# A change to a kernel

A Trainium2 kernel in Tile. Each change is traced through the code before it is run; then its result is given, and at the end why.

## The inputs

From the reference program:

~~~python
D_MODEL = 1024
BATCH = 1
SEQ = 256
DEPTH = 1
CHUNK = 64
SB_BLOCK = 128
SB_HEADS = 8
SB_HEAD_DIM = 64
SB_WIDTH = SB_HEADS * SB_HEAD_DIM
RET_HEADS = 8
RET_QK_DIM = 64
RET_V_DIM = 128
RET_QK_WIDTH = RET_HEADS * RET_QK_DIM
RET_V_WIDTH = RET_HEADS * RET_V_DIM
IN_COLS = 3 * SB_WIDTH + 2 * RET_QK_WIDTH + 2 * RET_V_WIDTH
N_BRANCHES = 2
ROPE_BASE = 10000.0
N_GROUPS = 4
EXPERTS_PER_GROUP = 4
N_EXPERTS = N_GROUPS * EXPERTS_PER_GROUP
TOP_K_IN_GROUP = 2
D_FF_EXPERT = 512
EPS = 1e-6
DEPTH_2 = 2
CTX_LEN = 256
GRID_W = 64
HEAD_DIM = 64
N_MOD = 9
D_FF = 2816
NEG_INF = -1e30
NA_HEADS = 4
NA_WIN_H_MAX = 8
NA_WIN_W = 16
NA_QCB = 16
NA_KCB = 32
NA_WIDTH = NA_HEADS * HEAD_DIM
POOL_WINDOWS = (2, 4, 8, 16)
POOL_GROUPS = 4
POOL_WIDTH = 256
POOL_GC = POOL_WIDTH // POOL_GROUPS
GQA_Q_HEADS = 8
GQA_KV_HEADS = 2
GQA_GROUP = GQA_Q_HEADS // GQA_KV_HEADS
GQA_QB = 128
GQA_Q_WIDTH = GQA_Q_HEADS * HEAD_DIM
GQA_KV_WIDTH = GQA_KV_HEADS * HEAD_DIM
ROPE_THETA = 10000.0
def setup_inputs(seed=0):
    out = dict(first_inputs(seed))
    for name, value in second_inputs(seed + 1).items():
        if name != "x":
            out[name + "_2"] = value
    return out
def setup_inputs(seed=0):
    import zlib
    import numpy as np
    out = dict(_drawn_inputs(seed))
    spreads = {}
    factors = {'b_gate': 4.472,
     'ret_norm_g': 8.0,
     'b_group_router': 8.0,
     'b_expert_router': 4.138,
     'norm_final_g': 2.752,
     'na_rpb_2': 21.489,
     'q_norm_g_2': 8.0,
     'k_norm_g_2': 8.0,
     'norm_ffn_g': 2.675}
    for name, (base, spread) in spreads.items():
        noise = np.random.default_rng([zlib.crc32(name.encode()), seed]).standard_normal(out[name].shape)
        drawn = base * np.exp(spread * noise) if base else spread * noise
        out[name] = __import__('jax').numpy.asarray(drawn.astype(out[name].dtype))
    for name, factor in factors.items():
        out[name] = (out[name] * factor).astype(out[name].dtype)
    return out
~~~

## The kernel

This version passes the check below. Parts that the changes do not touch are left out, as marked.

~~~python
from contextlib import ExitStack
import numpy as np
import concourse.bass as bass
import concourse.tile as tile
from concourse import mybir
F32 = mybir.dt.float32
F32R = mybir.dt.float32r
I32 = mybir.dt.int32
AF = mybir.ActivationFunctionType
ALU = mybir.AluOpType
AX = mybir.AxisListType
PSUM = bass.MemoryType.PSUM
D = 1024
KD = 8
S = 256
T2 = 512
EPS = 1e-6
# ... lines 18 to 27 left out
def shape_constants():
# ... lines 29 to 33 left out
    ones = np.ones((128, 128), f4)
# ... lines 35 to 67 left out
    for h in range(8):
        lg = np.log1p(-(2.0 ** (-5.0 - h)))
        s_, t_ = p[:, None], p[None, :]
        same = (s_ // 64) == (t_ // 64)
# ... lines 72 to 75 left out
    pc = np.zeros((128, 2, 256), f4)
    for j in range(2):
        for m in range(128):
            w = (2, 4, 8, 16)[j * 2 + m // 64]
            lo = np.clip(t - w // 2, 0, 256)
            hi = np.clip(t - w // 2 + w, 0, 256)
# ... lines 82 to 84 left out
    c0 = np.clip(qc - 8, 0, 48)
# ... lines 86 to 92 left out
    before = (p[:, None] < p[None, :]).astype(f4)
# ... lines 94 to 101 left out
    slot = np.tile(np.arange(64, dtype=f4), (128, 1))
# ... lines 103 to 109 left out
def vec_rows(inputs):
    rows = []
# ... lines 112 to 116 left out
    return np.ascontiguousarray(np.concatenate(rows, axis=0))
class Stop(Exception):
    pass
def body(tc, I, out, probe=None):
# ... lines 121 to 126 left out
    for _ in main:
        for _ in range(n):
            if next(side, None) is None:
                break
    for _ in side:
        pass
class Builder:
    def __init__(self, tc, I, out, ctx, probe):
        self.tc, self.I, self.out, self.ctx, self.probe = tc, I, out, ctx, probe
        self.nc = tc.nc
        self.const = self.pool("const", 1)
        self.raw = self.pool("raw", 3)
        self.scr = self.pool("scr", 7)
        self.ps = self.pool("ps", 1, space=PSUM)
        self.raw_more, self.raw_loop, self.raw_n = None, None, 0
    def pool(self, name, bufs, **k):
        return self.ctx.enter_context(self.tc.tile_pool(name=name, bufs=bufs, **k))
    def sub(self, name, bufs):
        return self.tc.tile_pool(name=name, bufs=bufs, reuse_waits="tile")
    def mm(self, name="mm"):
        return self.ps.tile([128, 512], F32, tag="mm", name=name, bufs=4)
    def a2(self, name="a2"):
        return self.ps.tile([128, 2, 512], F32, tag="a2", name=name, bufs=2)
    def s512(self, name="sc"):
        return self.scr.tile([128, 512], F32, tag="s", name=name)
    def small(self, shape, name, dt=F32):
        return self.scr.tile(shape, dt, tag="sm_" + name, name=name, bufs=2)
    def dump(self, name, ap):
        if self.probe and name == self.probe[0]:
            self.nc.sync.dma_start(self.probe[1], ap)
            raise Stop
# ... lines 158 to 164 left out
        return p.tile([128, 2048], F32, tag="raw", name="raw")
# ... lines 166 to 169 left out
    def rows(self, w, r0, k, c0, cols):
        return self.load(w[r0:r0 + 128 * k, c0:c0 + cols].rearrange("(k p) c -> p k c", p=128), k, cols)
# ... lines 172 to 179 left out
    def split_a(self, hi, lo, src):
        self.nc.scalar.activation(hi, src, AF.Copy)
        self.nc.vector.tensor_tensor(lo, src, hi.bitcast(F32), ALU.subtract)
# ... lines 183 to 185 left out
        mm = self.nc.tensor.matmul
# ... lines 187 to 193 left out
    def proj(self, w, r0, k, c0, ntile, act, n, cons):
        for c in range(0, ntile, 2):
            v = self.rows(w, r0, k, c0 + c * 128, 256)
            for i in range(2):
# ... lines 198 to 201 left out
                yield True
    def rsqrt(self, v, n, name):
        V = self.nc.vector
        sh = self.small([128, n], name + "_i", I32)
        V.tensor_scalar(sh, v.bitcast(I32), 1, None, ALU.logical_shift_right)
        y = self.small([128, n], name + "_y", I32)
        V.tensor_scalar(y, sh, -1.0, float(0x5F3759DF), ALU.mult, ALU.add)
        y = y.bitcast(F32)
        a = self.small([128, n], f"{name}_a")
        for it in range(3):
            V.tensor_tensor(a, y, y, ALU.mult)
            V.tensor_tensor(a, a, v, ALU.mult)
            V.tensor_scalar(a, a, -0.5, 1.5, ALU.mult, ALU.add)
            V.tensor_tensor(y, y, a, ALU.mult)
        return y
    def sumsq(self, v, ss, col, scale=None):
        nc = self.nc
        acc = None
        for j in range(KD):
            sq = self.s512("sq")[:, :S]
            hs = self.h[:, j, v * S:(v + 1) * S]
            if scale is None:
                nc.scalar.activation(sq, hs, AF.Square)
            else:
                nc.scalar.activation(sq, hs, AF.Square, scale=scale(j))
            if acc is None:
                acc = sq
            else:
                a2 = self.s512("sqa")[:, :S]
                nc.vector.tensor_tensor(a2, acc, sq, ALU.add)
                acc = a2
        for t in range(2):
            nc.tensor.matmul(ss[:, col + t:col + t + 1], acc[:, t * 128:(t + 1) * 128], self.ones[:, 0:1],
                             start=True, stop=True)
    def spread(self, r, name):
        n = r.shape[-1]
        rb = self.mm(name)
        for t in range(n):
            self.nc.tensor.transpose(rb[:, t * 128:(t + 1) * 128], r[:, t:t + 1].to_broadcast([128, 128]),
                                     self.ident)
        return rb[:, :n * 128]
    def rstd(self, v, name):
        ss = self.mm("ss")
        self.sumsq(v, ss, 0)
        m = self.small([128, 2], "nv")
        self.nc.vector.tensor_scalar(m, ss[:, :2], 1.0 / D, EPS, ALU.mult, ALU.add)
        return self.rsqrt(m, 2, "nr")
    def apply(self, v, rb, A, B, full=None):
        nc = self.nc
        sl = slice(v * S, (v + 1) * S)
        for j in range(KD):
            t = full[:, j, :] if full is not None else self.s512("xt")[:, :S]
            nc.vector.scalar_tensor_tensor(t, self.h[:, j, sl], A(j), rb, ALU.mult, ALU.mult)
            hi, lo = self.xH[:, j, sl], self.xL[:, j, sl]
            if full is not None:
                continue
            if B is None:
                self.split_a(hi, lo, t)
            else:
                nc.scalar.activation(hi, t, AF.Identity, bias=B(j))
                nc.vector.scalar_tensor_tensor(lo, t, B(j), hi.bitcast(F32), ALU.add, ALU.subtract)
    def norm2(self, l, n, v):
        rb = self.spread(self.rstd(v, "n2"), "rb")
        self.apply(v, rb, lambda j: self.amod[:, l, n, j, v:v + 1],
                   lambda j: self.mods[:, l, 3 * n * 8 + j, v:v + 1])
    def setup(self):
        nc, I = self.nc, self.I
        C = self.const
        sqc = C.tile([128, 896], F32, name="sqc")
        nc.scalar.dma_start(sqc[:, :256], I["k_sq"][:, :256])
        nc.gpsimd.dma_start(sqc[:, 256:], I["k_sq"][:, 256:])
        self.ident, self.ones, self.tri, self.perm1, self.perm2, self.flip, self.before = (
            sqc[:, i * 128:(i + 1) * 128] for i in range(7))
        self.h = C.tile([128, KD, T2], F32, name="h")
        self.xH = C.tile([128, KD, T2], F32R, name="xH")
        self.xL = C.tile([128, KD, T2], F32R, name="xL")
        self.load_tokens(I["x"], 0)
        self.vectors()
        k = C.tile([128, 136], F32, name="ksmall")
        nc.gpsimd.dma_start(k, I["k_small"])
        self.nam, self.bl2, self.rank4 = k[:, :64], k[:, 64:66], k[:, 66:70]
        self.sel2, self.slot = k[:, 70:72], k[:, 72:136]
        self.sT = C.tile([128, KD, 32], F32, name="sT")
# ... lines 285 to 290 stand in the diff
    def load_tokens(self, src, c0):
        nc = self.nc
        for t in range(2):
            for q in range(2):
                xt = self.s512("xt")
                nc.sync.dma_start(xt, src[0, t * 128:(t + 1) * 128, q * 512:(q + 1) * 512])
                p = self.mm("xp")
                for j in range(4):
                    nc.tensor.transpose(p[:, j * 128:(j + 1) * 128], xt[:, j * 128:(j + 1) * 128], self.ident)
                nc.vector.tensor_copy(self.h[:, q * 4:q * 4 + 4, c0 + t * 128:c0 + (t + 1) * 128],
                                      p.rearrange("p (j t) -> p j t", j=4))
    def vectors(self):
        nc, I, C = self.nc, self.I, self.const
        rows = self.s512("vrows")[:, :128]
        nc.scalar.dma_start(rows, I["vec_rows"])
        brow = self.s512("brow")[:72, :256].rearrange("p (l c) -> p l c", l=2)
        nc.scalar.dma_start(brow, I["b_ada_2"].rearrange("l (r c) -> r l c", c=128))
        self.voff, pos = {}, 0
        for name, n in VECS:
            self.voff[name] = pos
            pos += n
        self.vT = C.tile([128, 128], F32, name="vT")
        p = self.mm("vp")
        nc.tensor.transpose(p[:, :128], rows, self.ident)
        nc.vector.tensor_copy(self.vT, p[:, :128])
        self.bT = C.tile([128, 2, 72], F32, name="bT")
        p = self.mm("bp")
        for l in range(2):
            nc.tensor.transpose(p[:, l * 72:(l + 1) * 72], brow[:, l, :], self.ident[:72, :72])
        nc.vector.tensor_copy(self.bT, p[:, :144].rearrange("p (l j) -> p l j", l=2))
    def vec(self, name, j, n=1):
        o = self.voff[name] + j
        return self.vT[:, o:o + n]
    def ada(self, l, c):
        nc = self.nc
        ps = self.mm("ada_ps")
        for kh in range(2):
            w = self.rows(self.I["w_ada_2"][l], kh * 512, 4, c * 512, 512)
            for g in range(4):
                nc.tensor.matmul(ps[g * 32:(g + 1) * 32, :], self.sT[:, kh * 4 + g, :], w[:, g, :],
                                 start=(kh == 0), stop=(kh == 1))
        sb = self.s512("ada_s")
        nc.vector.tensor_copy(sb, ps)
        pt = self.mm("ada_t")
        for q in range(4):
            nc.tensor.matmul(pt[:, q * 2:q * 2 + 2], sb[:, q * 128:(q + 1) * 128], self.sel2,
                             start=True, stop=True)
        nc.vector.tensor_tensor(self.mods[:, l, c * 4:c * 4 + 4, :],
                                pt[:, :8].rearrange("p (q v) -> p q v", v=2),
                                self.bT[:, l, c * 4:c * 4 + 4, None].to_broadcast([128, 4, 2]), ALU.add)
        if c % 6 == 5:
            n = c // 6
            for v in range(2):
                nc.vector.scalar_tensor_tensor(
                    self.amod[:, l, n, :, v], self.mods[:, l, (3 * n + 1) * 8:(3 * n + 2) * 8, v], 1.0,
                    self.vec("ng", (l * 3 + n) * 8, 8), ALU.add, ALU.mult)
            nc.vector.tensor_scalar(self.gmod[:, l, n], self.mods[:, l, (3 * n + 2) * 8:(3 * n + 3) * 8, :],
                                    1.0 if n == 1 else 0.5, None, ALU.mult)
    def adas(self, l, cs):
        for c in cs:
            self.ada(l, c)
            yield True
    def ffn(self, l, n, up, dn, vs, side, after):
        nc = self.nc
        N = 256 * len(vs)
        full = slice(0, N)
        half = lambda v: slice(v * S, (v + 1) * S)
        with self.sub("hid", 8) as hp, self.sub("rawf", 4) as self.raw_more:
            f0 = 0
            for pi, nf in enumerate(PARTS):
                hid = []
                for c in range(nf // 2):
                    c0 = (f0 + 2 * c) * 128
                    va = self.rows(up, 0, KD, c0, 256)
                    vb = self.rows(up, 0, KD, NFF * 128 + c0, 256)
                    todo = []
                    for i in range(2):
                        cs = slice(i * 128, (i + 1) * 128)
                        p = self.a2("pab")
                        todo.append((self.split_w(va[:, :, cs]), p[:, 0, :]))
                        todo.append((self.split_w(vb[:, :, cs]), p[:, 1, :]))
# ... lines 372 to 377 left out
                        else:
                            for w, o in todo:
                                self.gemm(o[:, full], w, self.xact(full))
                        for z in range(0, len(todo), 2):
                            pa, pb = todo[z][1][:, full], todo[z + 1][1][:, full]
                            s = self.s512("fs")[:, full]
                            nc.scalar.activation(s, pa, AF.Silu)
                            t = self.s512("ft")[:, full]
                            nc.vector.tensor_tensor(t, s, pb, ALU.mult)
                            hH = hp.tile([128, N], F32R, tag="hH", name="hH")
                            hL = hp.tile([128, N], F32R, tag="hL", name="hL")
                            self.split_a(hH, hL, t)
                            hid.append((hH, hL))
# ... lines 391 to 402 left out
                else:
# ... lines 404 to 406 left out
                    for v in sorted(vs):
                        for d in range(KD):
                            cs = slice(d % 2 * 128, d % 2 * 128 + 128)
# ... lines 410 to 426 left out
    def block1(self):
        nc, I = self.nc, self.I
        w_in = I["w_in"][0]
        rb = self.spread(self.rstd(0, "n1"), "rb")
        self.apply(0, rb, lambda j: self.vec("mix", j), None)
        act = self.xact(slice(0, S))
        drain = lambda g: [None for _ in g]
# ... lines 434 to 436 left out
        with self.sub("wsp1", 4) as self.wsp, self.sub("b1", 1) as P:
# ... lines 438 to 455 left out
            def rcons(dst):
                def f(t, p):
                    s = self.s512("rs")[:, :S]
                    nc.scalar.activation(s, p, AF.Copy)
                    pp = self.mm("rp")[:, :S]
# ... lines 461 to 466 left out
            with self.sub("sb", 1) as Q, self.sub("sbw", 2) as W:
# ... lines 468 to 475 left out
                drain(self.proj(w_in, 0, KD, 0, 4, act, S, cp(q, 0.125)))
                drain(self.proj(w_in, 0, KD, 512, 4, act, S, cp(kt, 1.0)))
                drain(self.proj(w_in, 0, KD, 1024, 4, act, S, vcons(v)))
# ... lines 479 to 517 left out
                def sb():
                    st1, st2 = {}, {}
                    for i in range(6):
                        if i < 4:
                            st1[i] = sb1(i)
                            yield True
                        if 0 <= i - 1 < 4:
                            st2[i - 1] = sb2(*st1.pop(i - 1))
                            yield True
                        if 0 <= i - 2 < 4:
                            sb3(i - 2, st2.pop(i - 2))
                            yield True
                main = chain(self.proj(w_in, 0, KD, 1536, 4, act, S, rcons(rq)),
                             self.proj(w_in, 0, KD, 2048, 4, act, S, rcons(rk)),
                             self.proj(w_in, 0, KD, 2560, 8, act, S, vcons(rv)),
                             self.proj(w_in, 0, KD, 3584, 8, act, S,
                                       lambda t, p: nc.vector.tensor_copy(rg[:, t, :], p)))
                def both():
                    for i, z in enumerate(main):
                        if i % 4 == 3:
                            self.ada(0, i // 4)
                        yield z
                weave(both(), sb(), 1)
            with self.sub("rt", 1) as G, self.sub("rtw", 2) as W:
                gates = G.tile([128, 16, S], F32, name="gates")
                ys = G.tile([128, 8, S], F32, name="ys")
                hs = [slice(0, 64), slice(64, 128)]
                def ret():
                    ss = self.mm("yss")
                    prev = None
                    for hp in range(5):
                        st = None
                        if hp < 4:
                            sc = self.a2("rsc")
# ... lines 552 to 557 left out
                            st = W.tile([128, 2, 384], F32, name="st")
# ... lines 559 to 561 left out
                            yield True
                        if prev is not None:
                            g = hp - 1
                            y = self.mm("ry")
                            for a in range(2):
                                vs = slice((2 * g + a) * 128, (2 * g + a + 1) * 128)
# ... lines 568 to 572 left out
                            yv = ys[:, 2 * g:2 * g + 2, :]
                            nc.vector.tensor_copy(yv, y.rearrange("p (a t) -> p a t", a=2))
                            sq = self.s512("ysq")
                            nc.scalar.activation(sq, yv.rearrange("p a t -> p (a t)"), AF.Square)
                            for t in range(4):
                                c = g * 4 + t
                                nc.tensor.matmul(ss[:, c:c + 1], sq[:, t * 128:(t + 1) * 128],
                                                 self.ones[:, 0:1], start=True, stop=True)
                            yield True
                        prev = st
                    vv = self.small([128, 16], "yv")
                    nc.vector.tensor_scalar(vv, ss[:, :16], 1.0 / 128, EPS, ALU.mult, ALU.add)
                    r = self.rsqrt(vv, 16, "yr")
                    for h in range(8):
                        nc.scalar.activation(rg[:, h, :], rg[:, h, :], AF.Silu)
                    yield True
                    for hp in range(4):
                        rbp = self.spread(r[:, 4 * hp:4 * hp + 4], "yrb")
                        yv = ys[:, 2 * hp:2 * hp + 2, :]
                        nc.vector.tensor_tensor(yv, yv, rbp.rearrange("p (a t) -> p a t", a=2), ALU.mult)
                        for a in range(2):
                            h = 2 * hp + a
                            nc.vector.scalar_tensor_tensor(ys[:, h, :], ys[:, h, :], self.vec("ret", h),
                                                           rg[:, h, :], ALU.mult, ALU.mult)
                            self.split_a(yrH[:, h, :], yrL[:, h, :], ys[:, h, :])
                        yield True
                main = chain(
                    self.proj(I["w_gate"][0], 0, KD, 0, 16, act, S,
                              lambda t, p: nc.vector.tensor_scalar(gates[:, t, :], p, self.vec("bg", t), None,
                                                                   ALU.add)),
                    self.sbout(gates, lambda k: (ysH[:, k, :], ysL[:, k, :])))
                weave(main, ret(), 1)
                mH, mL = self.xH[:, :, :S], self.xL[:, :, :S]
                def mcons(t, p):
                    s = self.s512("ms")[:, :S]
                    nc.vector.tensor_tensor(s, p, gates[:, 8 + t, :], ALU.mult)
                    nc.vector.tensor_tensor(s, gates[:, t, :], s, ALU.add)
                    self.split_a(mH[:, t, :], mL[:, t, :], s)
                drain(self.proj(I["w_ret_out"][0], 0, KD, 0, 8, lambda k: (yrH[:, k, :], yrL[:, k, :]), S, mcons))
                def hcons(t, p):
                    hs = self.h[:, t, :S]
                    nc.vector.tensor_tensor(hs, hs, p, ALU.add)
                drain(self.proj(I["w_out"][0], 0, KD, 0, 8, lambda k: (mH[:, k, :], mL[:, k, :]), S, hcons))
        self.dump("h1", self.h[:, :, :S])
    def sbout(self, gates, act):
        nc = self.nc
        gv = gates.rearrange("p t s -> p (t s)")
        for i in range(4):
            nc.scalar.activation(gv[:, i * 1024:(i + 1) * 1024], gv[:, i * 1024:(i + 1) * 1024], AF.Sigmoid)
        yield from self.proj(self.I["w_sb_out"][0], 0, 4, 0, 8, act, S,
                             lambda t, p: nc.vector.tensor_tensor(gates[:, t, :], p, gates[:, t, :], ALU.mult))
# ... lines 624 to 767 stand in the diff
        ss = self.mm("ss2")
        self.sumsq(0, ss, 0)
        self.sumsq(0, ss, 2, lambda j: self.vec("fin1", j))
        m = self.small([128, 2], "nv")
        V.tensor_scalar(m, ss[:, 0:2], 1.0 / D, EPS, ALU.mult, ALU.add)
        r1 = self.rsqrt(m, 2, "nr")
        m2 = self.small([128, 2], "nv2")
        V.tensor_tensor(m2, r1, r1, ALU.mult)
        V.tensor_tensor(m2, m2, ss[:, 2:4], ALU.mult)
        V.tensor_scalar(m2, m2, 1.0 / D, EPS, ALU.mult, ALU.add)
        r2 = self.rsqrt(m2, 2, "nr2")
        r = self.small([128, 4], "nr12")
        V.tensor_tensor(r[:, 0:2], r1, r2, ALU.mult)
        V.tensor_copy(r[:, 2:4], r1)
        rb = self.spread(r, "rb")
        am = self.small([128, KD], "am")
        V.tensor_tensor(am, self.amod[:, 0, 0, :, 0], self.vec("fin1", 0, 8), ALU.mult)
        self.apply(0, rb[:, :S], lambda j: am[:, j:j + 1], lambda j: self.mods[:, 0, j, 0:1])
        for j in range(KD):
# ... lines 787 to 802 stand in the diff
            m = A([128, 2, 1], name + "m")
# ... lines 804 to 836 stand in the diff
        V.reciprocal(g1, dn)
        g2 = A([128, 2, 1], "g2")
# ... lines 839 to 857 stand in the diff
        w_in = I["w_in_2"][l]
        NX = 512 if full else 256
        with self.sub("mx", 1) as P, self.sub("mxw", 2) as W:
            rot = P.tile([128, 512], F32, name="rot2")
            nc.gpsimd.dma_start(rot, I["k_rot"][:, 512:])
            cos, sin = rot[:, :256], rot[:, 256:]
            pcn = P.tile([128, 2, 256], F32, name="pcn")
            nc.gpsimd.dma_start(pcn, I["k_pool"].rearrange("p (j t) -> p j t", j=2))
            bias = P.tile([128, 2, 4, 256], F32, name="bias")
            rp = I["na_rpb_2"]
            for qt in range(2):
                for half in range(2):
                    qr = 2 * qt + half
                    for hh in range(4):
                        off = rp.offset + ((l * 4 + hh) * 15 + 7 - qr) * 31 - 48
                        nc.gpsimd.dma_start(
                            bias[half * 64:half * 64 + 64, qt, hh, :].rearrange("p (r c) -> p r c", r=4),
                            bass.AP(tensor=rp.tensor, offset=off, ap=[[1, 64], [31, 4], [1, 64]]))
            bv = bias.rearrange("p a b (r c) -> p (a b r) c", c=64)
            nc.gpsimd.tensor_tensor(bv, bv, self.nam[:, None, :].to_broadcast([128, 32, 64]), ALU.add)
# ... lines 878 to 891 left out
            ss = self.a2("qss").rearrange("p a b -> p (a b)")
            g8 = P.tile([128, 1], F32, name="g8")
            nc.vector.tensor_scalar(g8, self.vec("qn", l), 0.125, None, ALU.mult)
            def cons(ct, p):
                n = p.shape[-1]
                if ct < 2:
                    nc.scalar.activation(qa[:, ct, :n], p, AF.Copy, scale=0.125)
                elif ct < 4:
                    nc.scalar.activation(ka[:, ct - 2, :n], p, AF.Copy)
# ... lines 901 to 904 left out
                elif ct < 8:
                    m = n // 256
                    nc.scalar.activation(ub[:, ct - 6, :m, 8:264],
                                         p.rearrange("p (m t) -> p m t", m=m), AF.Copy)
                else:
# ... lines 910 to 913 left out
                    for tt in range(n // 128):
                        c = (t * 4 + tt) * 2
                        nc.tensor.matmul(ss[:, c:c + 2], sq[:, tt * 128:(tt + 1) * 128], self.bl2,
                                         start=True, stop=True)
            def width(ct):
                return 512 if (full or ct in (2, 3, 4, 5, 12, 13)) else 256
            def weights(c):
                v = self.rows(w_in, 0, KD, c * 256, 256)
                return [self.split_w(v[:, :, i * 128:(i + 1) * 128]) for i in range(2)]
            first = []
            for c in (6, 4):
                for i, w in enumerate(weights(c)):
                    first.append((2 * c + i, w, self.mm("pj")))
            for v in range(2):
                sl = slice(v * S, (v + 1) * S)
# ... lines 929 to 933 left out
            def rest():
                for c in (5, 0, 1, 2, 3):
                    for i, w in enumerate(weights(c)):
# ... lines 937 to 939 left out
                        self.gemm(p, w, self.xact(slice(0, n)))
                        cons(ct, p)
                        yield True
            def side():
                yield from self.qk_norm(l, ss, qc, k2, g8, cos, sin, full, P)
                yield from self.attend(1, qc, k2, vc, None, oF, full, W)
# ... lines 946 to 950 left out
            for _ in self.attend(0, qa, ka, va, bias, oF, full, W):
                pass
            for t in range(4):
                self.split_a(self.xH[:, 4 + t, :NX], self.xL[:, 4 + t, :NX], oF[:, t, :NX])
            for v in range(NX // S):
                for _ in self.proj(I["w_out_2"][l], 0, KD, 0, 8, self.xact(slice(v * S, (v + 1) * S)), S,
                                   lambda t, p: self.residual(p, t, l, 1, v)):
                    pass
                self.norm2(l, 2, v)
        self.dump(f"m_{l}", self.h)
    def qk_norm(self, l, ss, qc, k2, g8, cos, sin, full, P):
# ... lines 962 to 973 left out
        for t in (4, 0, 1, 2, 3):
# ... lines 975 to 985 left out
            pp = self.mm("qpp")[:, :256]
# ... lines 987 to 1000 left out
    def attend(self, kind, q, k, v, bias, oF, full, W):
        nc = self.nc
        mm = nc.tensor.matmul
# ... lines 1004 to 1008 left out
        def scores(hp, qt):
# ... lines 1010 to 1031 left out
            mx = W.tile([128, 4], F32, name="mx", bufs=3)[:, :n]
# ... lines 1033 to 1087 left out
    def pool_mix(self, l, ub, pcn, pw, NX):
        nc = self.nc
        G = nc.gpsimd
        m = NX // 256
        for j in range(2):
            y = self.s512("py")[:, :NX]
            for v in range(m):
# ... lines 1095 to 1098 left out
                lo = 64 if j == 0 else 0
# ... lines 1100 to 1107 left out
                yv = y[:, v * 256:(v + 1) * 256]
# ... lines 1109 to 1131 left out
    def run(self):
        I = self.I
# ... lines 1134 to 1157 left out
def kernel(**inputs):
# ... lines 1159 to 1162 left out
    I = {}
    for name, a in arrays.items():
        I[name] = nc.dram_tensor(name, a.shape, mybir.dt.from_np(a.dtype), kind="ExternalInput").ap()
# ... lines 1166 to 1170 left out
~~~

## The check

Each version is built for the chip and then run in the instruction-level simulator with its race detector on. The run must end, and the outputs must be finite and agree with the reference within bounds. A version can fail by a data race, a semaphore race, a deadlock, NaN or inf, wrong values, a read of memory that it has not written, or a refusal by the build. The simulator fills memory that was never written with NaN and refuses most reads of bytes that still belong to an earlier tile. Tile gives a tile its slot at its first write; tiles of one tag take their slots in the order in which the code first writes them, while other ready work may be reordered; a deadlock over slots is found when the kernel is built.

## Change 1, to the kernel above

~~~diff
--- before.py
+++ after.py
@@ -285,6 +285,13 @@
         nc.vector.memset(self.sT, 0.0)
         for v in range(2):
             nc.scalar.activation(self.sT[:, :, v], self.vec("c", v * 8, 8), AF.Silu)
+        self.wr = C.tile([128, KD, 20], F32, name="wr")
+        nc.gpsimd.dma_start(self.wr[:, :, 0:4], I["w_group_router"][0].rearrange("(k p) c -> p k c", p=128))
+        nc.gpsimd.dma_start(self.wr[:, :, 4:20], I["w_expert_router"][0].rearrange("(k p) c -> p k c", p=128))
+        self.br = C.tile([128, 20], F32, name="br")
+        for ap, c0, n in ((I["b_group_router"], 0, 4), (I["b_expert_router"], 4, 16)):
+            nc.gpsimd.dma_start(self.br[:, c0:c0 + n],
+                                bass.AP(tensor=ap.tensor, offset=ap.offset, ap=[[0, 128], [1, n]]))
         self.mods = C.tile([128, 2, 72, 2], F32, name="mods")
         self.amod = C.tile([128, 2, 3, KD, 2], F32, name="amod")
         self.gmod = C.tile([128, 2, 3, KD, 2], F32, name="gmod")
@@ -624,144 +631,164 @@
     def moe(self):
         nc, I = self.nc, self.I
         V = nc.vector
-        with self.sub("rawm", 4) as self.raw_more, self.sub("moe", 1) as P, self.sub("moew", 2) as W:
-            wr = P.tile([128, KD, 20], F32, name="wr")
-            nc.gpsimd.dma_start(wr[:, :, 0:4], I["w_group_router"][0].rearrange("(k p) c -> p k c", p=128))
-            nc.gpsimd.dma_start(wr[:, :, 4:20], I["w_expert_router"][0].rearrange("(k p) c -> p k c", p=128))
-            br = P.tile([128, 20], F32, name="br")
-            for ap, c0, n in ((I["b_group_router"], 0, 4), (I["b_expert_router"], 4, 16)):
-                nc.gpsimd.dma_start(br[:, c0:c0 + n],
-                                    bass.AP(tensor=ap.tensor, offset=ap.offset, ap=[[0, 128], [1, n]]))
-            hn = P.tile([128, KD, S], F32, name="hn")
-            rb = self.spread(self.rstd(0, "n1b"), "rb")
-            self.apply(0, rb, lambda j: self.vec("ffn", j), None, full=hn)
+        with self.sub("rawm", 4) as self.raw_more, self.sub("moe", 1) as P, self.sub("moew", 1) as W:
+            hg = P.tile([128, KD, S], F32, name="hg")
+            ss = self.mm("ss")
+            self.sumsq(0, ss, 0)
+            for j in range(KD):
+                V.tensor_scalar(hg[:, j, :], self.h[:, j, :S], self.vec("ffn", j), None, ALU.mult)
+            m = self.small([128, 2], "nv")
+            V.tensor_scalar(m, ss[:, :2], 1.0 / D, EPS, ALU.mult, ALU.add)
+            rs = self.rsqrt(m, 2, "nr")
             lg = self.mm("lg")
             for t in range(2):
                 for k in range(KD):
-                    nc.tensor.matmul(lg[:, t * 20:t * 20 + 20], hn[:, k, t * 128:(t + 1) * 128], wr[:, k, :],
-                                     start=(k == 0), stop=(k == KD - 1))
-            comb, sel = self.route(lg, br, P)
-            self.load_tokens(I["ctx_2"], 256)
-            self.norm2(0, 0, 1)
+                    nc.tensor.matmul(lg[:, t * 20:t * 20 + 20], hg[:, k, t * 128:(t + 1) * 128],
+                                     self.wr[:, k, :], start=(k == 0), stop=(k == KD - 1))
+            comb, sel = self.route(lg, rs, P)
             pp = self.mm("pos")
             nc.tensor.matmul(pp[:, 0:16], self.before, sel[:, 0, :], start=True, stop=True)
             nc.tensor.matmul(pp[:, 16:32], self.before, sel[:, 1, :], start=True, stop=False)
             nc.tensor.matmul(pp[:, 16:32], self.ones, sel[:, 0, :], start=False, stop=True)
+            for t in range(2):
+                nc.tensor.matmul(pp[:, 32:48], self.ones, sel[:, t, :], start=(t == 0), stop=(t == 1))
+            mc = P.tile([128, 1], F32, name="mc")
+            V.tensor_reduce(mc, pp[:, 32:48], AX.X, ALU.max)
+            mi = P.tile([128, 1], I32, name="mi")
+            V.tensor_scalar(mi, mc, -1.0, None, ALU.add)
+            V.tensor_scalar(mi, mi, 6, None, ALU.logical_shift_right)
             pos = P.tile([128, 2, 16], F32, name="pos")
             V.scalar_tensor_tensor(pos, pp[:, :32].rearrange("p (t e) -> p t e", t=2), 1.0, sel,
                                    ALU.add, ALU.mult)
             V.tensor_scalar(pos, pos, -1.0, None, ALU.add)
-            cnt = self.mm("cnt")
+            hH = [P.tile([128, 1024], F32R, name=f"hnH{t}") for t in range(2)]
+            hL = [P.tile([128, 1024], F32R, name=f"hnL{t}") for t in range(2)]
             for t in range(2):
-                nc.tensor.matmul(cnt[:, 0:16], self.ones, sel[:, t, :], start=(t == 0), stop=(t == 1))
-            mc = P.tile([128, 1], F32, name="mc")
-            V.tensor_reduce(mc, cnt[:, 0:16], AX.X, ALU.max)
-            mi = P.tile([128, 1], I32, name="mi")
-            V.tensor_scalar(mi, mc, -1.0, None, ALU.add)
-            V.tensor_scalar(mi, mi, 6, None, ALU.logical_shift_right)
+                for q in range(2):
+                    p = self.a2("hnt")[:, 0, :] if q else self.mm("hnt")
+                    for j in range(4):
+                        nc.tensor.transpose(p[:, j * 128:(j + 1) * 128],
+                                            hg[:, q * 4 + j, t * 128:(t + 1) * 128], self.ident)
+                    hi, lo = hH[t][:, q * 512:(q + 1) * 512], hL[t][:, q * 512:(q + 1) * 512]
+                    nc.scalar.activation(hi, p, AF.Copy, scale=rs[:, t:t + 1])
+                    V.scalar_tensor_tensor(lo, p, rs[:, t:t + 1], hi.bitcast(F32), ALU.mult, ALU.subtract)
+            self.gates_of_route()
             more = nc.values_load(mi[0:1, 0:1], min_val=0, max_val=3)
+            order = [(p, c) for p in range(8) for c in range(12)]
+            ready = {pc: self.expert_chunk(*pc) for pc in order[:7]}
             pos2 = P.tile([128, 2, 16], F32, name="pos2")
             V.tensor_copy(pos2, pos)
-            with self.sub("rawo", 2) as self.raw_loop, self.tc.For_i(0, more, 1):
+            with self.sub("rawo", 1) as self.raw_loop, self.tc.For_i(0, more, 1):
                 V.tensor_scalar(pos2, pos2, -64.0, None, ALU.add)
-                self.experts(pos2, comb, hn, P, W)
+                for _ in self.experts(pos2, comb, hH, hL, P, W, {}):
+                    pass
             self.raw_loop = None
-            self.experts(pos, comb, hn, P, W)
-            self.dump("h2", self.h[:, :, :S])
+            for p in self.experts(pos, comb, hH, hL, P, W, ready):
+                if p == 2:
+                    self.load_tokens(I["ctx_2"], 256)
+                    self.norm2(0, 0, 1)
             self.raw_more = None
         self.after_moe()
-    def experts(self, pos, comb, hn, P, W):
+    def expert_chunk(self, p, c):
+        I = self.I
+        e = 2 * p + c % 2
+        if c < 8:
+            return self.rows(I[("w_exp_gate", "w_exp_up")[c // 4]][0, e], c // 2 % 2 * 512, 4, 0, 512)
+        return self.rows(I["w_exp_down"][0, e], (c - 8) // 2 * 256, 2, 0, 1024)
+    def experts(self, pos, comb, hH, hL, P, W, ready):
         nc, I = self.nc, self.I
         V = nc.vector
-        hH = [W.tile([128, 1024], F32R, tag="yH", name="hnH") for _ in range(2)]
-        hL = [W.tile([128, 1024], F32R, tag="yL", name="hnL") for _ in range(2)]
-        for t in range(2):
-            for q in range(2):
-                p = self.mm("hnt")
-                for j in range(4):
-                    nc.tensor.transpose(p[:, j * 128:(j + 1) * 128],
-                                        hn[:, q * 4 + j, t * 128:(t + 1) * 128], self.ident)
-                self.split_a(hH[t][:, q * 512:(q + 1) * 512], hL[t][:, q * 512:(q + 1) * 512], p)
+        mm = nc.tensor.matmul
         G = self.xH[:, :, :S].rearrange("p (t k) s -> p t k s", t=2)
         GT = self.xL[:, :, :S]
-        for t in range(2):
-            V.tensor_tensor(G[:, t].rearrange("p k (e s) -> p k e s", s=64),
-                            self.slot[:, None, None, :].to_broadcast([128, 4, 4, 64]),
-                            pos[:, t].rearrange("p (k e) -> p k e", k=4)[:, :, :, None].to_broadcast(
-                                [128, 4, 4, 64]), ALU.is_equal)
         xg = P.tile([128, KD, 1024], F32, name="xg")
-        for k in range(KD):
-            p = self.a2("xgp")
-            cs = slice(k * 128, (k + 1) * 128)
-            for n in range(2):
-                gs = [G[:, t, 2 * n:2 * n + 2, :] for t in range(2)]
-                o = p[:, n, :].rearrange("p (k s) -> p k s", k=2)
-                nc.tensor.matmul(o, hH[0][:, cs], gs[0], start=True, stop=False)
-                nc.tensor.matmul(o, hL[0][:, cs], gs[0], start=False, stop=False)
-                nc.tensor.matmul(o, hH[1][:, cs], gs[1], start=False, stop=False)
-                nc.tensor.matmul(o, hL[1][:, cs], gs[1], start=False, stop=True)
-            nc.scalar.activation(xg[:, k, :512], p[:, 0, :], AF.Copy)
-            V.tensor_copy(xg[:, k, 512:], p[:, 1, :])
+        def chunk(p, c):
+            w = ready.pop((p, c), None)
+            return w if w is not None else self.expert_chunk(p, c)
+        def gather(n):
+            for t in range(2):
+                V.tensor_tensor(G[:, t, 2 * n:2 * n + 2].rearrange("p k (e s) -> p k e s", s=64),
+                                self.slot[:, None, None, :].to_broadcast([128, 2, 4, 64]),
+                                pos[:, t, 8 * n:8 * n + 8].rearrange("p (k e) -> p k e", k=2)[
+                                    :, :, :, None].to_broadcast([128, 2, 4, 64]), ALU.is_equal)
+            gs = [G[:, t, 2 * n:2 * n + 2, :] for t in range(2)]
+            for k in range(KD):
+                p = self.mm("xgp")
+                cs = slice(k * 128, (k + 1) * 128)
+                o = p.rearrange("p (k s) -> p k s", k=2)
+                mm(o, hH[0][:, cs], gs[0], start=True, stop=False)
+                mm(o, hL[0][:, cs], gs[0], start=False, stop=False)
+                mm(o, hH[1][:, cs], gs[1], start=False, stop=False)
+                mm(o, hL[1][:, cs], gs[1], start=False, stop=True)
+                if k % 2:
+                    nc.scalar.activation(xg[:, k, n * 512:(n + 1) * 512], p, AF.Copy)
+                else:
+                    V.tensor_copy(xg[:, k, n * 512:(n + 1) * 512], p)
         gf = lambda t, p, a=0, n=128: G[:, t, p // 2, p % 2 * 128 + a:p % 2 * 128 + a + n].bitcast(F32)
-        gp = self.mm("gsp")
-        for p in range(8):
-            for a in range(2):
-                for t in range(2):
-                    e = 2 * p + a
-                    nc.tensor.matmul(gp[a * 64:a * 64 + 64, p:p + 1], gf(t, p, a * 64, 64),
-                                     comb[:, t, e:e + 1], start=(t == 0), stop=(t == 1))
         gs = P.tile([128, 8], F32, name="gs")
-        V.tensor_copy(gs, gp[:, :8])
-        for p2 in range(4):
-            pt = self.mm("gtp")
-            for i in range(2):
-                for t in range(2):
-                    nc.tensor.transpose(pt[:, (i * 2 + t) * 128:(i * 2 + t + 1) * 128], gf(t, 2 * p2 + i),
-                                        self.ident)
-            nc.scalar.activation(GT[:, 2 * p2:2 * p2 + 2, :], pt.rearrange("p (i s) -> p i s", i=2), AF.Copy)
+        def slot_gates(n):
+            gp = self.mm("gsp")
+            for p in range(4 * n, 4 * n + 4):
+                for a in range(2):
+                    for t in range(2):
+                        e = 2 * p + a
+                        mm(gp[a * 64:a * 64 + 64, p:p + 1], gf(t, p, a * 64, 64), comb[:, t, e:e + 1],
+                           start=(t == 0), stop=(t == 1))
+            V.tensor_copy(gs[:, 4 * n:4 * n + 4], gp[:, 4 * n:4 * n + 4])
+            for p2 in range(2 * n, 2 * n + 2):
+                pt = self.mm("gtp")
+                for i in range(2):
+                    for t in range(2):
+                        nc.tensor.transpose(pt[:, (i * 2 + t) * 128:(i * 2 + t + 1) * 128],
+                                            gf(t, 2 * p2 + i), self.ident)
+                nc.scalar.activation(GT[:, 2 * p2:2 * p2 + 2, :], pt.rearrange("p (i s) -> p i s", i=2), AF.Copy)
+        gather(0)
         for p in range(8):
             es = (2 * p, 2 * p + 1)
             pr = self.a2("egu")
-            for m, nm in enumerate(("w_exp_gate", "w_exp_up")):
+            for m in range(2):
                 for kh in range(2):
-                    w = [self.rows(I[nm][0, e], kh * 512, 4, 0, 512) for e in es]
+                    w = [chunk(p, m * 4 + kh * 2 + a) for a in range(2)]
                     for kk in range(4):
                         for a in range(2):
-                            nc.tensor.matmul(pr[a * 64:a * 64 + 64, m, :],
-                                             xg[:, kh * 4 + kk, es[a] * 64:es[a] * 64 + 64], w[a][:, kk, :],
-                                             start=(kh == 0 and kk == 0), stop=(kh == 1 and kk == 3))
+                            mm(pr[a * 64:a * 64 + 64, m, :],
+                               xg[:, kh * 4 + kk, es[a] * 64:es[a] * 64 + 64], w[a][:, kk, :],
+                               start=(kh == 0 and kk == 0), stop=(kh == 1 and kk == 3))
+            if p % 4 == 0:
+                slot_gates(p // 4)
+            if p == 1:
+                gather(1)
             s = self.s512("es")
             nc.scalar.activation(s, pr[:, 0, :], AF.Silu)
             V.scalar_tensor_tensor(s, s, gs[:, p:p + 1], pr[:, 1, :], ALU.mult, ALU.mult)
             pt = self.mm("ept")
             for f in range(4):
                 nc.tensor.transpose(pt[:, f * 128:(f + 1) * 128], s[:, f * 128:(f + 1) * 128], self.ident)
-            hT = W.tile([128, 4, 128], F32, name="hT")
+            hT = W.tile([128, 4, 128], F32, name="hT", bufs=2)
             V.tensor_copy(hT, pt.rearrange("p (f s) -> p f s", f=4))
             y = self.a2("ey")
             for fh in range(2):
-                w = [self.rows(I["w_exp_down"][0, e], fh * 256, 2, 0, 1024) for e in es]
+                w = [chunk(p, 8 + fh * 2 + a) for a in range(2)]
                 for ff in range(2):
                     f = fh * 2 + ff
                     for n in range(2):
                         for a in range(2):
-                            nc.tensor.matmul(y[a * 64:a * 64 + 64, n, :], hT[:, f, a * 64:a * 64 + 64],
-                                             w[a][:, ff, n * 512:(n + 1) * 512], start=(f == 0), stop=(f == 3))
-            yH = W.tile([128, 1024], F32R, tag="yH", name="yH")
-            yL = W.tile([128, 1024], F32R, tag="yL", name="yL")
-            yv = y.rearrange("p n c -> p (n c)")
+                            mm(y[a * 64:a * 64 + 64, n, :], hT[:, f, a * 64:a * 64 + 64],
+                               w[a][:, ff, n * 512:(n + 1) * 512], start=(f == 0), stop=(f == 3))
+            yH = W.tile([128, 1024], F32R, name="yH")
+            yL = W.tile([128, 1024], F32R, name="yL")
             for n in range(2):
-                self.split_a(yH[:, n * 512:(n + 1) * 512], yL[:, n * 512:(n + 1) * 512],
-                             yv[:, n * 512:(n + 1) * 512])
+                self.split_a(yH[:, n * 512:(n + 1) * 512], yL[:, n * 512:(n + 1) * 512], y[:, n, :])
             for i in range(4):
                 o = self.mm("eo")
                 for dd in range(2):
                     cs = slice((2 * i + dd) * 128, (2 * i + dd + 1) * 128)
                     os_ = o[:, dd * 256:(dd + 1) * 256]
-                    nc.tensor.matmul(os_, yH[:, cs], GT[:, p, :], start=True, stop=False)
-                    nc.tensor.matmul(os_, yL[:, cs], GT[:, p, :], start=False, stop=True)
+                    mm(os_, yH[:, cs], GT[:, p, :], start=True, stop=False)
+                    mm(os_, yL[:, cs], GT[:, p, :], start=False, stop=True)
                 hs = self.h[:, 2 * i:2 * i + 2, :S]
                 V.tensor_tensor(hs, hs, o.rearrange("p (d s) -> p d s", d=2), ALU.add)
+            yield p
     def after_moe(self):
         nc = self.nc
         V = nc.vector
@@ -787,16 +814,19 @@
             hs = self.h[:, j, :S]
             V.scalar_tensor_tensor(hs, hs, self.vec("fin1", j), rb[:, S:], ALU.mult, ALU.mult)
         self.dump("x2", self.h[:, :, :S])
-    def route(self, lg, br, P):
+    def route(self, lg, rs, P):
         nc = self.nc
         V = nc.vector
         A = lambda shape, name: P.tile(shape, F32, name="rt_" + name)
         L = A([128, 2, 20], "L")
-        V.tensor_tensor(L, lg[:, :40].rearrange("p (t c) -> p t c", t=2),
-                        br[:, None, :].to_broadcast([128, 2, 20]), ALU.add)
+        for t in range(2):
+            V.scalar_tensor_tensor(L[:, t, :], lg[:, t * 20:t * 20 + 20], rs[:, t:t + 1], self.br,
+                                   ALU.mult, ALU.add)
         gl = L[:, :, 0:4]
         rk = self.rank4[:, None, :].to_broadcast([128, 2, 4])
-        def onehot(x, mx, name):
+        def onehot(x, name):
+            mx = A([128, 2, 1], name + "x")
+            V.tensor_reduce(mx, x, AX.X, ALU.max)
             e = A([128, 2, 4], name + "e")
             V.tensor_tensor(e, x, mx.to_broadcast([128, 2, 4]), ALU.is_equal)
             V.tensor_tensor(e, e, rk, ALU.mult)
@@ -804,33 +834,43 @@
             V.tensor_reduce(m, e, AX.X, ALU.max)
             o = A([128, 2, 4], name + "o")
             V.tensor_tensor(o, e, m.to_broadcast([128, 2, 4]), ALU.is_equal)
-            return o
-        gm = A([128, 2, 1], "gm")
-        V.tensor_reduce(gm, gl, AX.X, ALU.max)
-        og = onehot(gl, gm, "g")
-        d = A([128, 2, 4], "d")
-        V.tensor_tensor(d, gl, gm.to_broadcast([128, 2, 4]), ALU.subtract)
-        nc.scalar.activation(d, d, AF.Exp)
-        den = A([128, 2, 1], "den")
-        V.tensor_reduce(den, d, AX.X, ALU.add)
-        pg = A([128, 2, 1], "pg")
-        V.reciprocal(pg, den)
+            return mx, o
+        gm, og = onehot(gl, "g")
         el = A([128, 2, 4, 4], "el")
         V.tensor_tensor(el, L[:, :, 4:20].rearrange("p t (g e) -> p t e g", g=4),
                         og[:, :, None, :].to_broadcast([128, 2, 4, 4]), ALU.mult)
         ig = A([128, 2, 4], "ig")
         V.tensor_reduce(ig, el, AX.X, ALU.add)
-        m1 = A([128, 2, 1], "m1")
-        V.tensor_reduce(m1, ig, AX.X, ALU.max)
-        o1 = onehot(ig, m1, "1")
+        m1, o1 = onehot(ig, "1")
         ig2 = A([128, 2, 4], "ig2")
         V.scalar_tensor_tensor(ig2, o1, -3.0e38, ig, ALU.mult, ALU.add)
-        m2 = A([128, 2, 1], "m2")
-        V.tensor_reduce(m2, ig2, AX.X, ALU.max)
-        o2 = onehot(ig2, m2, "2")
+        m2, o2 = onehot(ig2, "2")
+        o12 = A([128, 2, 4], "o12")
+        V.tensor_tensor(o12, o1, o2, ALU.add)
+        comb = A([128, 2, 16], "comb")
+        sel = A([128, 2, 16], "sel")
+        def spread(dst, o):
+            for t in range(2):
+                V.tensor_tensor(dst[:, t].rearrange("p (g e) -> p g e", g=4),
+                                og[:, t, :, None].to_broadcast([128, 4, 4]),
+                                o[:, t, None, :].to_broadcast([128, 4, 4]), ALU.mult)
+        spread(sel, o12)
+        self.route_gates = (gl, gm, m1, m2, o1, o2, comb, spread, A)
+        return comb, sel
+    def gates_of_route(self):
+        nc = self.nc
+        V = nc.vector
+        gl, gm, m1, m2, o1, o2, comb, spread, A = self.route_gates
+        d = A([128, 2, 4], "d")
+        V.tensor_tensor(d, gl, gm.to_broadcast([128, 2, 4]), ALU.subtract)
         e2 = A([128, 2, 1], "e2")
         V.tensor_tensor(e2, m2, m1, ALU.subtract)
+        nc.scalar.activation(d, d, AF.Exp)
         nc.scalar.activation(e2, e2, AF.Exp)
+        den = A([128, 2, 1], "den")
+        V.tensor_reduce(den, d, AX.X, ALU.add)
+        pg = A([128, 2, 1], "pg")
+        V.reciprocal(pg, den)
         dn = A([128, 2, 1], "dn")
         V.tensor_scalar(dn, e2, 1.0, None, ALU.add)
         g1 = A([128, 2, 1], "g1")
@@ -839,19 +879,10 @@
         V.tensor_tensor(g2, e2, g1, ALU.mult)
         V.tensor_tensor(g1, g1, pg, ALU.mult)
         V.tensor_tensor(g2, g2, pg, ALU.mult)
-        o12 = A([128, 2, 4], "o12")
-        V.tensor_tensor(o12, o1, o2, ALU.add)
         V.tensor_tensor(o1, o1, g1.to_broadcast([128, 2, 4]), ALU.mult)
         V.tensor_tensor(o2, o2, g2.to_broadcast([128, 2, 4]), ALU.mult)
         V.tensor_tensor(o1, o1, o2, ALU.add)
-        comb = A([128, 2, 16], "comb")
-        sel = A([128, 2, 16], "sel")
-        for dst, o in ((comb, o1), (sel, o12)):
-            for t in range(2):
-                V.tensor_tensor(dst[:, t].rearrange("p (g e) -> p g e", g=4),
-                                og[:, t, :, None].to_broadcast([128, 4, 4]),
-                                o[:, t, None, :].to_broadcast([128, 4, 4]), ALU.mult)
-        return comb, sel
+        spread(comb, o1)
     def mix(self, l):
         nc, I = self.nc, self.I
         full = l == 0
~~~

### Trace

1. Hunks in order.
   - `setup` gains const tiles `wr` [128,8,20] and `br` [128,20], written by gpsimd DMAs.
   - `moe`:
     - `hg` replaces `hn`, and the logits come from unnormalised `hg`.
     - The counts move into `pp[:, 32:48]`.
     - `hH`/`hL` become four tiles of pool `moe`, and `moew` goes from 2 buffers to 1.
     - Seven weight chunks are loaded into `ready` before the loop.
     - Pool `rawo` goes from 2 buffers to 1.
     - The context load and `norm2` move to the yield at p == 2.
   - `experts` becomes a generator with `chunk`, `gather(n)` and `slot_gates(n)`.
   - `route` scales by `rs`, and the gate arithmetic moves to `gates_of_route`.

2. `self.wr` and `self.br`: who writes them? `wr[:, :, 0:4]` and `4:20` cover all 20 columns. `br` columns 0:4 and 4:20 cover all 20. Both are assigned in `setup` under the names that `moe` and `route` read, so these bytes are written.

3. Logits. The old product was (h·rstd·g)·wr. The new one is (h·g)·wr, then `scalar_tensor_tensor(L[:, t, :], lg[...], rs[:, t:t + 1], self.br, mult, add)`. Tokens lie on partitions in `lg`, and `rs` holds one rstd per token with column t per half, so the algebra agrees. Only `lg` is a PSUM tensor input; `rs` and `br` are in SBUF. The operands are legal.

4. `pp` now holds three column groups in one bank: 0:16, 16:32 and 32:48. Could `start=True` of the third group spoil the second? The Trainium skill's PSUM page says such a matmul clears the has_written bits of the whole bank and quadrants, not the data. The second group has ended with `stop=True` before the third begins, so its sum survives. This rests on TensorE keeping these matmuls in the written order, although their columns are disjoint. `lg` needs that too: its group t=0 must end before t=1 starts, although `hg[:, 0]` makes k=0 of both groups ready early.

5. `hH` and `hL`: q=0 uses an `mm` bank and q=1 uses half of an `a2` tile. ACT writes `hi` = p·rs, and VectorE writes `lo` = p·rs − hi. Tokens are on partitions after the transposes, so `rs[:, t:t + 1]` is the right scalar. `rs` lives in a `small` tag of two buffers; the next allocation of that tag is in `norm2` at p == 2, after the last use of `rs`. Closed.

6. Gates: `d`, `e2`, `den` and `comb` are written in `gates_of_route()`, called before the loop and before either `experts` call. `o12` and `sel` are formed from `o1` and `o2` before these are scaled in place. The order is right.

7. G, xg and GT by halves.
   - `gather(0)` writes k 0..1 of both t, which is pairs 0..3. `gf` for p=3 uses row 1, columns 128:256, so it is inside.
   - `gather(1)` runs at p=1, before p=4 reads `xg` columns 512 and up.
   - `slot_gates(0)` at p=0 fills `gs[:, 0:4]` and GT 0..3 before they are used there. `slot_gates(1)` at p=4 fills the rest.
   - The inner `gs` list in `gather` is local to that function.
   - `load_tokens` and `norm2` at p == 2 write columns 256:512 of `h`, `xH` and `xL`, while G and GT lie in 0:256. These are disjoint.

8. Space, by what changed: `moew` goes from 2·(4+4+2) = 20 KiB to 4+4+2·2 = 12 KiB. The four hnH/hnL tiles add 16 KiB. `rawo` loses one buffer of 2048·4 = 8 KiB. The net change is about zero, and `wr`/`br` only move. So the lost `rawo` slot pays for the rest.

9. Slots of the weight chunks. A gate chunk is 4·512 = 2048 elements, one whole raw tile; a down chunk is 2·1024, also one tile. `order[:7]` takes (0,0)..(0,6), seven tiles, equal to `raw` 3 plus `rawm` 4. They are live from before the loop until the last `experts` call. How `load` chooses between `raw`, `raw_more` and `raw_loop` is in left-out lines. If the loop drew on `raw` or `rawm`, it would wait for tiles that are freed only after the loop, so the printed structure leaves `rawo` for the loop body.

10. Does one slot serve the body? In the loop `ready` is `{}`, so every chunk is loaded.
    - First trip, p=0, m=0, kh=0: `w = [chunk(p, m * 4 + kh * 2 + a) for a in range(2)]` makes tiles A (expert 0) and B (expert 1), in one tag with one buffer.
    - A takes the slot. B can be written only when A is released, after A's last reader, the matmul kk=3, a=0.
    - Code order on TensorE is (kk0,a0 reads A), (kk0,a1 reads B), (kk1,a0 reads A), ..., (kk3,a0 reads A), (kk3,a1 reads B).
    - In this order (kk0,a1) waits for B, B waits for A's release, and the release waits for (kk3,a0), which stands behind (kk0,a1). That is a cycle.

11. Can the scheduler break it by moving (kk1..3,a0) forward? They write partitions 0–63 of `pr[:, m, :]`, while a=1 writes 64–127: disjoint bytes in one bank. Dependencies are kept per bank, and two TensorE instructions in one bank get queue order. Step 4 shows that `lg` and `pp` need such an order between disjoint columns of one bank. With it, (kk1,a0) may not pass (kk0,a1), and the cycle stays. Were disjoint partitions left free, the four a=0 matmuls could go first and one slot would suffice; the printed lines do not fully exclude that.

12. The same shape recurs at a middle trip (p=3, m=1, kh=1) and at the last (p=7, fh=1): `w` for the down projection again has two tiles, read alternately under `for a in range(2)` in bank n of `y`. The old `rawo` of 2 held exactly such a pair. The loop's trip count does not matter, because the body is built even when `more` is 0.

13. The call after the loop: pair (0,1) is ready; chunk 7 needs an eighth tile and waits for chunk 0, whose matmuls need only chunks 0 and 1. That one advances.

14. Weighing. Routing, accumulation, halves and operands hold on the printed lines. The fault met first is the slot cycle in the loop body: two raw tiles used alternately from a pool with one buffer. It would be found when the kernel is built. The forecast is a deadlock; the remaining doubt is the freedom to reorder matmuls on disjoint partitions, and the left-out pool choice.

Verdict before the run: it deadlocks (chance of passing: 27 in 100).

### Result

The version deadlocked.

~~~text
DeadlockException: Deadlock detected!
Tile raw_3376 (needed by I-3377, InstDMACopy from kernel.py::168) is waiting for a slot of tag 'raw' (without tag= or offset=, a tile's tag is its name) of pool 'rawo' (bufs=1); all of that tag's slots are held by raw_3374.
If the tiles on a line above must be live at the same time, raise bufs= for their tag or give some of them another tag.
  line 1198, in kernel: with tile.TileContext(nc) as tc:
~~~

## Trying a fix

Steps 9 to 12 of the trace found this. `raw_3376` is expert 1's chunk B. It waits on the one slot of `rawo`, which `raw_3374`, chunk A, keeps until its last matmul, queued behind one that reads B. Both `w` pairs need A finished before B is read, or a second slot.

~~~diff
--- before.py
+++ after.py
@@ -749,9 +749,9 @@
             for m in range(2):
                 for kh in range(2):
-                    w = [chunk(p, m * 4 + kh * 2 + a) for a in range(2)]
-                    for kk in range(4):
-                        for a in range(2):
+                    for a in range(2):
+                        w = chunk(p, m * 4 + kh * 2 + a)
+                        for kk in range(4):
                             mm(pr[a * 64:a * 64 + 64, m, :],
-                               xg[:, kh * 4 + kk, es[a] * 64:es[a] * 64 + 64], w[a][:, kk, :],
+                               xg[:, kh * 4 + kk, es[a] * 64:es[a] * 64 + 64], w[:, kk, :],
                                start=(kh == 0 and kk == 0), stop=(kh == 1 and kk == 3))
             if p % 4 == 0:
@@ -769,11 +769,11 @@
             y = self.a2("ey")
             for fh in range(2):
-                w = [chunk(p, 8 + fh * 2 + a) for a in range(2)]
-                for ff in range(2):
-                    f = fh * 2 + ff
-                    for n in range(2):
-                        for a in range(2):
+                for a in range(2):
+                    w = chunk(p, 8 + fh * 2 + a)
+                    for ff in range(2):
+                        f = fh * 2 + ff
+                        for n in range(2):
                             mm(y[a * 64:a * 64 + 64, n, :], hT[:, f, a * 64:a * 64 + 64],
-                               w[a][:, ff, n * 512:(n + 1) * 512], start=(f == 0), stop=(f == 3))
+                               w[:, ff, n * 512:(n + 1) * 512], start=(f == 0), stop=(f == 3))
             yH = W.tile([128, 1024], F32R, name="yH")
             yL = W.tile([128, 1024], F32R, name="yL")
~~~

Each chunk is now read to its end before the next is loaded, so one `rawo` slot serves all 96 chunks of the body, and no byte is added. The two accumulation groups stay in separate partition halves, each still begun by its own start matmul. A second `rawo` slot would have cost 8 KiB in a space that step 8 shows balanced. The risk left is a fault behind this one, such as the seven early chunks against the left-out pool choice, or a race. Chance of passing: 82 in 100.

The patched version passed the check.

The run confirms that with both products reordered the build no longer deadlocks and all checks pass; the patched version was not run on a chip. The patch cures the fault, but it also reaches the call after the loop, where by step 13 seven buffers allow the pair (this rests on left-out lines for the choice of pool), and gives up the alternation between the two partition halves there too. Neither hunk was run alone. The cause calls `raw_3376` "expert 1's chunk B"; that is likely, but the message does not say it.

## Why change 1 failed

A tile holds its slot until its last accessor is done; this follows from the message together with the scheduler's release rule. With one slot, a matmul may therefore wait for a new tile only if no reader of the tile that holds the slot has to come after that matmul. The same alternating reads, then of `self.rows` tiles, were harmless before the change, because `rawo` had 2 buffers.

On a chip. The build stops while the instructions are being ordered, so no program exists and nothing reaches a chip.

The trace in hindsight. The forecast was right. Step 10 decided it. Step 9 rested on left-out lines for the choice of pool; the message settles that the loop draws on `rawo`. Step 11 left open whether the a=0 matmuls could run ahead; the build's deadlock settles that they did not break the cycle. Recounted: seven ready chunks against 3 + 4 buffers; `moew` from 20 to 12 KiB, four added tiles of 4 KiB and 8 KiB off `rawo`, net zero. Step 12's down-projection pair has the same shape. The first run stopped without naming it, and the patched version treats it too, so no run shows it failing alone.

To carry over. When a pool's buffer count is cut, count, wherever code draws on it, how many tiles of the tag are read up to the first one's last reader, that one included. If those reads have to keep the written order, and each of the other tiles still has a reader to come when the last of them is first read, fewer slots than that make a cycle, which is found at build time.
